# A change to a kernel

A Trainium2 kernel in raw Bass. Each change is traced through the code before it is run; then its result is given, and at the end why.

## The inputs

From the reference program:

~~~python
D_MODEL = 1024
BATCH = 1
SEQ = 256
DEPTH = 2
MEM_LEN = 256
HEAD_DIM = 64
ROPE_THETA = 500000.0
ROPE_DIM = HEAD_DIM // 4
NORM_EPS = 1e-5
POOL_WINDOWS = (2, 4, 8, 16)
POOL_GROUPS = 4
POOL_GROUP_DIM = D_MODEL // 16
POOL_DIM = POOL_GROUPS * POOL_GROUP_DIM
MOBA_HEADS = (D_MODEL - POOL_DIM) // HEAD_DIM
MOBA_DIM = MOBA_HEADS * HEAD_DIM
MOBA_BLOCK = 256
MOBA_TOPK = 3
MOBA_QC = 16
AB_IN = POOL_DIM + 3 * MOBA_DIM
NSA_HEADS = D_MODEL // HEAD_DIM
NSA_GROUPS = 4
NSA_HPG = NSA_HEADS // NSA_GROUPS
NSA_KV_DIM = NSA_GROUPS * HEAD_DIM
CMP_LEN = 32
CMP_STRIDE = 16
CMP_HIDDEN = 4 * HEAD_DIM
SLC_BLOCK = 64
SLC_TOPN = 16
WINDOW = 512
NSA_QC = 32
FORCE_SCORE = 1e4
C_IN = NSA_HEADS * HEAD_DIM + 6 * NSA_KV_DIM + 3 * NSA_HEADS
XA_HEADS = 4
XA_DIM = XA_HEADS * HEAD_DIM
D_FF = 2816
N_EXPERTS = 8
TOP_K = 2
D_FF_EXPERT = 3584
N_EVEN = (DEPTH + 1) // 2
N_ODD = DEPTH // 2
kernel_name = 'hybrid_pool_moba_nsa_moe_decoder'
~~~

The reference program's inputs, by name, type and shape:

~~~text
x: float32 [1, 256, 1024]
mem: float32 [1, 256, 1024]
positions: int32 [256]
norm_g: float32 [2, 3, 1024]
mem_g: float32 [1024]
final_g: float32 [1024]
w_in_ab: float32 [1, 1024, 2560]
pool_w: float32 [1, 4, 64, 64]
pool_scale: float32 [1, 256]
w_out_ab: float32 [1, 1024, 1024]
ffn_w_gate: float32 [1, 1024, 2816]
ffn_w_up: float32 [1, 1024, 2816]
ffn_w_down: float32 [1, 2816, 1024]
w_in_c: float32 [1, 1024, 2608]
cmp_pe_k: float32 [1, 32, 64]
cmp_pe_v: float32 [1, 32, 64]
cmp_k_w1: float32 [1, 2048, 256]
cmp_k_w2: float32 [1, 256, 64]
cmp_v_w1: float32 [1, 2048, 256]
cmp_v_w2: float32 [1, 256, 64]
w_out_c: float32 [1, 1024, 1024]
router_w: float32 [1, 1024, 8]
moe_w_gate: float32 [1, 8, 1024, 3584]
moe_w_up: float32 [1, 8, 1024, 3584]
moe_w_down: float32 [1, 8, 3584, 1024]
xa_wq: float32 [2, 1024, 256]
xa_wkv: float32 [2, 1024, 512]
xa_wo: float32 [2, 256, 1024]
~~~

## The kernel

This version passes the check below. Parts that the changes do not touch are left out, as marked.

~~~python
import math
from contextlib import ExitStack, contextmanager
import numpy as np
import concourse.bass as bass
from concourse import mybir
F32 = mybir.dt.float32
F32R = mybir.dt.float32r
BF16 = mybir.dt.bfloat16
I32 = mybir.dt.int32
U32 = mybir.dt.uint32
ALU = mybir.AluOpType
ACT = mybir.ActivationFunctionType
AX = mybir.AxisListType.X
P = 128
D = 1024
S = 256
TT = S // P
KD = D // P
DH = 64
# ... lines 20 to 24 left out
POOL = 256
MOBA = D - POOL
MOBA_UNITS = MOBA // 256
GROUPS = 4
# ... lines 29 to 31 left out
KV = 256
# ... lines 33 to 38 left out
ESTEP = 512
# ... lines 40 to 48 left out
SCALE = DH ** -0.5
# ... lines 50 to 53 left out
DV = DH + 1
QA0, KA0, VA0 = POOL, POOL + MOBA, POOL + 2 * MOBA
KC0, VC0, KS0 = D, D + KV, D + 2 * KV
VS0 = D + 3 * KV
VW0 = VS0 + GROUPS * DV
KW0 = VW0 + GROUPS * DV
GL0 = KW0 + KV
U_COLS = GL0 + 48
KV_COLS = 256 + 4 * DV
# ... lines 63 to 65 left out
    def value(self, sem):
        n = self.n.get(sem.name, 0)
        per = self.per.get(sem.name, 0)
        return n if self.i is None or not per else self.i * per + n
    def next(self, sem, k=1):
        self.n[sem.name] = self.n.get(sem.name, 0) + k
        return self.value(sem)
    @contextmanager
    def loop(self, eng, start, count, per):
        before = dict(self.n)
# ... lines 76 to 91 left out
def build(nc, x, mem, positions, norm_g, mem_g, final_g, w_in_ab, pool_w, pool_scale, w_out_ab,
# ... lines 93 to 96 left out
    with ctx:
        def sb(name, shape, dt=F32):
# ... lines 99 to 101 left out
        def align(name, into, to=ALIGN, off=0):
# ... lines 103 to 119 left out
        before = sb("before", [P, P], BF16)
# ... lines 121 to 168 left out
        def early(name, shape, dt=F32):
# ... lines 170 to 174 left out
        kvm = early("kvm", [P, 2, TT, KV_COLS])
        mem_x = kvm[:, :, :, :].rearrange("p l t c -> p (l t c)")[:, 0:TT * D].rearrange("p (t d) -> p t d", t=TT)
        kvm_v = kvm[:, :, :, 256:KV_COLS].rearrange("p l t (h d) -> p l t h d", d=DV)
# ... lines 178 to 190 left out
        v_heads = u[:, :, VA0:VA0 + 12 * DV].rearrange("p t (h d) -> p t h d", d=DV)
        align("before_attention", trunk)
        attention = ExitStack()
        att = attention.enter_context(nc.sbuf_tensor("att", [P, 6144], F32))
# ... lines 195 to 199 left out
        probs = [att[:, 4608:6144], att[:, 1536:3072]]
        moba_qT = att[:, 0:1536].rearrange("p (i j s) -> p i j s", i=MOBA_UNITS, j=2)
        moba_kT = att[:, 3072:4608].rearrange("p (i j s) -> p i j s", i=MOBA_UNITS, j=2)
        nsa_probs = [att[:, 4608:6144], att[:, 3072:4608]]
# ... lines 204 to 209 stand in the diff
        vbd = late[0:8 * NCMP, 0:1024].rearrange("p (g h d) -> p g h d", g=2, h=8)
        rt_c = late[:, 1024:2048].rearrange("p (j t h r) -> p j t h r", j=4, t=TT, h=16)
# ... lines 212 to 214 left out
        x_pT = late[:, 0:2048].rearrange("p (k c) -> p k c", k=4)
        x_qT = u[:, 0, D:D + 512].rearrange("p (j s) -> p j s", j=2)
        x_kT = [kvm[:, layer, :, 0:256] for layer in range(2)]
# ... lines 218 to 240 left out
        ps = ctx.enter_context(nc.psum_tensor("ps", [P, 8, 512], F32))
# ... lines 242 to 248 left out
        act_turn_full, act_turn_done = sem("act_turn_full"), sem("act_turn_done")
        dve_turn_full, dve_turn_done = sem("dve_turn_full"), sem("dve_turn_done")
        scores_ready, nmax_ready, probs_ready = sem("scores_ready"), sem("nmax_ready"), sem("probs_ready")
        two_nmax_ready = sem("two_nmax_ready")
        pv_full, pv_done = sem("pv_full"), sem("pv_done")
# ... lines 254 to 372 left out
        def like(dst, src):
            if len(dst.shape) == 4:
                return src.rearrange("p (g h d) -> p g h d", g=2, h=4)
            return by_head(src) if len(dst.shape) == 3 else src
        def prob_of(buf, causal_, tt):
            if causal_ and tt == 0:
                return buf[:, 0:512].rearrange("p (c k) -> p c k", c=4)
            at = 512 if causal_ else tt * 1024
# ... lines 381 to 386 stand in the diff
        def by_dve(causal_, tt, kc):
            return (tt, kc) == (1, 0) if causal_ else kc == 0
# ... lines 389 to 395 left out
        def _(sp):
            t = Tally()
            def load(slot, dsts_srcs, depth):
# ... lines 399 to 404 left out
                for dst, src in dsts_srcs(slot):
                    sp.dma_start(dst, src).then_inc(weights_ready[slot], 16)
# ... lines 407 to 461 left out
            def expert(slot, kind, step, e):
                def of(w):
                    return w[0, bass.ds(e, 1)].rearrange("e r c -> (e r) c")
                if kind == "d":
                    dst = slot_rows(slot, 4)
                    src = of(moe_w_down)[step * ESTEP:(step + 1) * ESTEP, :].rearrange("(k p) n -> p k n", p=P)
                else:
                    dst = slot_cols(slot, ESTEP)
                    src = cols(of(moe_w_gate if kind == "g" else moe_w_up), step * ESTEP, ESTEP)
                sp.dma_start(dst, src).then_inc(weights_ready[slot], 16)
# ... lines 472 to 490 left out
        def _(pool):
# ... lines 492 to 538 left out
            pool.wait_ge(pv_done, 2 * (MOBA_UNITS + 1))
            for rounds_ in range(NE - 1, 2 * NE - 1, TT):
                pool.dma_start(results[rounds_ * P:(rounds_ + TT) * P, :], x[0]).then_inc(results_filled, 16)
            pool.wait_ge(pv_done, 2 * (MOBA_UNITS + 1 + 2 + 8))
# ... lines 543 to 578 left out
        def _(pe):
# ... lines 580 to 636 left out
            def project(n, fresh=None, needs=None, after={}, between=None):
                each = span(n) // n
                b = [acc(tt) for tt in range(TT)]
                for q, ks in enumerate([range(k, min(k + each, KD)) for k in range(0, KD, each)]):
                    if fresh is not None:
                        pe.wait_ge(hT_lo_ready, fresh + ks[-1] // 2 + 1)
# ... lines 643 to 645 left out
                              (k - ks[0]) * n, n, k == 0, k == KD - 1) for tt in range(TT) for k in ks]
                    split_part(terms, acc_full[0] if ks[-1] == KD - 1 else None, weights_used if q == 0 else None,
# ... lines 648 to 654 stand in the diff
                    st = split_part.k % F_STAGES
                    split_part.k += 1
                    for k in range(4 * q, 4 * q + 4):
                        if k % 2 == 0:
                            pe.wait_ge(hT_lo_ready, fresh + k // 2 + 1)
                        for pr in range(2):
                            w = f_w_hi[:, st, (k % 4) * 256 + pr * P:(k % 4) * 256 + (pr + 1) * P]
                            one = pe.matmul(ps[:, b[pr], 0:S], w, hT_hi[:, k, :], start=(k == 0), stop=False, skip_group_check=True)
                            if k == pr == 0:
                                one.then_inc(weights_used, 1)
                            pe.matmul(ps[:, b[pr], 0:S], w, hT_lo[:, k, :], start=False, stop=False, skip_group_check=True)
                    if q == 0:
                        turn_half(xs, 1, x_before)
                    pe.wait_ge(f_lo_ready, t.value(f_lo_ready))
                    for pr in range(2):
                        for k in range(4 * q, 4 * q + 4):
                            mm = pe.matmul(ps[:, b[pr], 0:S], f_w_lo[:, st, (k % 4) * 256 + pr * P:(k % 4) * 256 + (pr + 1) * P],
                                           hT_hi[:, k, :], start=False, stop=(k == KD - 1), skip_group_check=True)
                        if q == 1 and pr == 0:
# ... lines 674 to 679 stand in the diff
                split_part.k += 2
                for c in range(2):
# ... lines 682 to 716 left out
            def turn(blocks, full, done, b, width=P, rows_=P):
                if b in (4, 5):
                    bank_free(full, done)
                for j, blk in enumerate(blocks):
                    mm = pe.transpose(ps[0:width, b, j * rows_:(j + 1) * rows_], blk, ident[0:rows_, 0:rows_])
                mm.then_inc(full, 1)
                t.next(full)
            def act_turn(blocks, width=P, rows_=P):
                turn(blocks, act_turn_full, act_turn_done, 4, width, rows_)
# ... lines 726 to 751 left out
            def turn_probs(a, buf, is_causal, between=None, only=None, last=False):
                for tt, kc in blocks_of(is_causal)[slice(0, None) if only is None else only]:
                    if between is not None and (tt, kc) == (1, 0):
                        between()
                    pe.wait_ge(probs_ready, 2 * a + tt + 1)
                    pr = prob_of(buf, is_causal, tt)
                    blocks = [pr[:, c, kc * P:(kc + 1) * P] for c in range(4)]
                    if last and tt == kc == 1:
                        turn(blocks, act_turn_full, act_turn_done, 0)
                    elif by_dve(is_causal, tt, kc):
                        dve_turn(blocks)
                    else:
# ... lines 764 to 772 stand in the diff
                        pe.wait_ge(pv_done, t.value(pv_full) - 1)
                    mine = [(j, kc) for j, (at, kc) in enumerate(blocks) if at == tt]
                    for c in range(4):
# ... lines 776 to 782 stand in the diff
            def keep_going(bank, n):
                for _ in range(n):
                    pe.matmul(ps[:, bank, :], zeros[:, 0:DH].bitcast(BF16), zeros[:, :].bitcast(BF16), start=True, stop=True,
# ... lines 786 to 797 stand in the diff
                keep_going(6, 10)
                x_turned[layer] = t.value(act_turn_full) + 1
                turn_probs(a, x_probs, False, lambda: keep_going(6, 3))
                y = t.value(xT_full)
                def turn_y(tt):
                    if layer == tt == 0:
                        keep_going(3, 3)
                    pe.wait_ge(heads_ready, t.next(heads_ready))
                    pe.wait_ge(act_turn_done, t.value(act_turn_full))
                    pe.wait_ge(dve_turn_done, t.value(dve_turn_full))
                    for n in range(2):
# ... lines 809 to 815 stand in the diff
                           lambda: turn_y(1))
# ... lines 817 to 846 left out
            for pr in range(2):
                for g in (2 * pr, 2 * pr + 1):
                    at = (g % 2) * DH
                    for st in range(TT):
                        mm = pe.matmul(ps[at:at + DH, 6, pr * S:(pr + 1) * S], u[:, st, g * DH:(g + 1) * DH], band[:, g, st, :],
                                       start=(st == 0), stop=(st == TT - 1), skip_group_check=True)
            mm.then_inc(pooled_full, 1)
            def first_k():
# ... lines 855 to 861 stand in the diff
                for pr in range(2):
                    for j in range(2):
                        half = slice(j * DH, (j + 1) * DH)
                        mm = pe.matmul(ps[half, 7, pr * S:(pr + 1) * S], pw[half, pr, :], pooled[half, pr, :], start=True, stop=True,
                                       skip_group_check=True)
                mm.then_inc(pooled_full, 1)
            pe.wait_ge(roped, 1)
            def moba_turn(i):
                act_turn(pairs_of((QA0 + i * 256, QA0 + i * 256 + P)))
                dve_turn(pairs_of((KA0 + i * 256, KA0 + i * 256 + P)))
            def moba_scores(i, between=None):
# ... lines 873 to 903 stand in the diff
                    after={0: lambda: moba_y(2)})
            fresh = t.value(xT_full)
            project(512, after={1: lambda: turn_half(xs, 0, x_before)})
            cross(0, fresh)
            fresh = t.value(xT_full) - 2
            def bank_of(s):
                return 4 + 2 * (1 - s % 2)
            def gate_up(s, parts, fresh=None, between=None):
                for q in parts:
                    if fresh is not None:
                        pe.wait_ge(hT_lo_ready, fresh + q + 1)
# ... lines 915 to 956 left out
            fresh = t.value(xT_full)
# ... lines 958 to 993 left out
            def compressed():
# ... lines 995 to 1004 left out
                mm.then_inc(dve_turn_full, 1)
                t.next(dve_turn_full)
            def cmp_scores():
                bank_free(dve_turn_full, dve_turn_done)
                pe.wait_ge(pv_done, t.value(pv_full))
# ... lines 1010 to 1020 left out
                mm.then_inc(dve_turn_full, 1)
# ... lines 1022 to 1026 left out
            def cmp_weighted():
                pe.wait_ge(act_turn_done, t.value(act_turn_full))
                for p in range(2):
                    for tt in range(TT):
                        pe.wait_ge(pv_done, t.value(pv_full) - 1)
                        pe.matmul(ps[:, 6 + tt, :], pcT[:, p, tt * P:(tt + 1) * P],
                                  vbd[:, p, :, :].rearrange("p h d -> p (h d)"), start=True, stop=True).then_inc(pv_full, 1)
                        t.next(pv_full)
            nsa = scores.k
            def nsa_scores(a, between=None):
                p, hp, br = a // 4, a // 2 % 2, a % 2
# ... lines 1038 to 1044 stand in the diff
                at = m // 2 * 512 + m % 2 * P
                y_turn(pairs_of((at, at + 256)))
# ... lines 1047 to 1052 left out
            pe.wait_ge(act_turn_done, t.value(act_turn_full))
            pe.wait_ge(dve_turn_done, t.value(dve_turn_full))
# ... lines 1055 to 1063 left out
            pe.wait_ge(act_turn_done, q1)
# ... lines 1065 to 1077 left out
            pe.wait_ge(act_turn_done, q2)
            pe.wait_ge(dve_turn_done, k1)
# ... lines 1080 to 1086 left out
            pe.wait_ge(act_turn_done, q3)
# ... lines 1088 to 1104 left out
            fresh = t.value(xT_full)
# ... lines 1106 to 1126 left out
            logits(6).then_inc(dve_turn_full, 1)
# ... lines 1128 to 1133 left out
            pe.matmul(ps[:, b, NE:2 * NE], before[:, :], member[:, 1, :], start=False, stop=True).then_inc(dve_turn_full, 1)
# ... lines 1135 to 1262 left out
        def _(sc_):
            t = Tally()
            def step(ins):
                ins.then_inc(act_step, 1)
# ... lines 1267 to 1273 stand in the diff
            def high(slot, q, width=PART, at=None):
                at = q * PART if at is None else at
                n = t.value(f_hi_ready)
                if t.i is not None or n >= F_STAGES:
                    sc_.wait_ge(f_part_used, n - F_STAGES + 1)
                sc_.activation(f_w_hi[:, high.k % F_STAGES, 0:width], ring[:, slot % RING, at:at + width],
                               ACT.Copy).then_inc(f_hi_ready, 1)
                t.next(f_hi_ready)
                high.k += 1
# ... lines 1283 to 1313 left out
            def exps(a, buf, is_causal, between=None, scale=None, two_first=None):
                for tt in range(TT):
                    if tt and between is not None:
                        between()
                    keys = P if is_causal and tt == 0 else S
                    pr = prob_of(buf, is_causal, tt)
                    if tt or two_first is None:
                        sc_.wait_ge(nmax_ready, 2 * a + tt + 1)
                    else:
                        sc_.wait_ge(two_nmax_ready, two_first)
                    for c in range(4):
                        if tt == 0 and c == 2 and two_first is not None:
                            sc_.wait_ge(nmax_ready, 2 * a + 1)
                        ins = sc_.activation(pr[:, c, :], ps[:, 2 * tt + c // 2, c % 2 * keys:(c % 2 + 1) * keys], ACT.Exp,
                                             bias=nmax[:, a % 2, 4 * tt + c:4 * tt + c + 1],
                                             scale=1.0 if scale is None else scale[:, tt:tt + 1])
                    ins.then_inc(probs_ready, 1)
            def turn_probs(to, is_causal, last=False):
                for k, (tt, kc) in enumerate(blocks_of(is_causal)):
# ... lines 1333 to 1339 stand in the diff
            def k_stands(layer):
                sc_.wait_ge(act_turn_full, t.next(act_turn_full))
                sc_.activation(x_kT[layer], ps[:, 4, :].rearrange("p (j s) -> p j s", j=2), ACT.Copy, scale=SCALE).then_inc(act_turn_done, 1)
            def cross(layer, slot, then=None):
# ... lines 1344 to 1356 left out
                sc_.activation(x_qT[:, 0, :], ps[:, (c - 1) % 2, 0:S], ACT.Copy).then_inc(acc_free[0], 1)
                sc_.activation(first_table[:, :], half_pi[:, :], ACT.Exp)
# ... lines 1359 to 1365 stand in the diff
                    sc_.wait_ge(xT_full, t.next(xT_full))
                    sc_.activation(hT_hi[:, 6:8, tt * P:(tt + 1) * P], ps[:, 4 + tt, 0:2 * P].rearrange("p (k s) -> p k s", k=2),
                                   ACT.Copy).then_inc(hT_hi_ready, 1)
# ... lines 1369 to 1384 left out
            for src in (pool_scale[0].rearrange("(k p) -> k p", p=P),
                        cmp_pe_k[0].rearrange("(j r) d -> j (r d)", r=2), cmp_pe_v[0].rearrange("(j r) d -> j (r d)", r=2)):
                sc_.dma_start(other_rows[rows_at:rows_at + src.shape[0], :], src).then_inc(rows_loaded, 16)
# ... lines 1388 to 1410 left out
            sc_.activation(cos[:, :, :], red[:, 1], ACT.Sin, scale=-1.0, bias=half_pi[:, 0:1]).then_inc(tables_ready, 1)
# ... lines 1412 to 1431 left out
            k_stands(0)
            take(kv_pieces(1, 0), m_rstd[:, 0:1])
            def moba_q(i):
                turned_block(moba_qT[:, i, :, :].rearrange("p j s -> p (j s)"), scale=SCALE)
# ... lines 1436 to 1454 stand in the diff
            arrived(8)
            for q in range(4):
# ... lines 1457 to 1475 left out
            def silus(s):
                for tt in range(TT):
                    sc_.activation(sgate[:, tt * FSTEP:(tt + 1) * FSTEP], ps[:, bank_of(s) + tt, 0:FSTEP], ACT.Silu,
                                   scale=rstd[:, tt:tt + 1]).then_inc(silu_ready, 1)
            def save_turned(s):
                sc_.wait_ge(turned, t.next(turned))
                sc_.activation(aT_hi[:, s % 2, :], ps[:, bank_of(s), :], ACT.Copy).then_inc(aT_hi_ready, 1)
# ... lines 1483 to 1549 left out
            def nsa_exps(a, between=None):
                exps(4 + a, nsa_probs[a % 2], True, between)
            gelu(0)
            nsa_q(0)
# ... lines 1554 to 1580 stand in the diff
            y_high(y_rows(3))
            high(MOE_FIRST - 4, 3)
# ... lines 1583 to 1597 left out
            def high_e(slot, parts=range(PARTS)):
                for q in parts:
# ... lines 1600 to 1604 left out
                    sc_.activation(w_hi[:, high_e.k % STAGES, :], raw(slot, q), ACT.Copy).then_inc(hi_ready, 1)
# ... lines 1606 to 1608 left out
            def scale_tokens(tt):
                sc_.wait_ge(tokens_gained, tt + 1)
                sc_.activation(h[:, tt, :], h[:, tt, :], ACT.Copy, scale=rstd[:, tt:tt + 1]).then_inc(tokens_ready, 1)
            def save_x():
                sc_.wait_ge(gathered, t.next(gathered))
                sc_.activation(x_hi[:, :, :].rearrange("p (b a) c -> p b (a c)", b=2), ps[:, 2:4, :], ACT.Copy).then_inc(x_hi_ready, 1)
            def save_down():
                sc_.activation(result[:, :].rearrange("p (c n) -> p c n", c=2), ps[:, 0:2, :], ACT.Copy).then_inc(result_ready, 1)
            def e_save_turned():
                sc_.wait_ge(e_turned, t.next(e_turned))
                sc_.activation(a_hi[:, :, :].rearrange("p a b -> p (a b)"), ps[:, 6, :], ACT.Copy).then_inc(a_hi_ready, 1)
            def expert(slots, first_=False, last_=False):
                for s in range(ESTEPS):
# ... lines 1622 to 1629 left out
                    if s == 5 and last_:
                        sc_.wait_ge(selT_full, t.next(selT_full))
                        sc_.activation(selT[:, :], ps[:, 7, 0:S], ACT.Copy).then_inc(selT_ready, 1)
# ... lines 1633 to 1656 left out
            for c in range(2):
                sc_.wait_ge(last_full[c], 1)
                sc_.activation(out_hi[:, c * 512:(c + 1) * 512], ps[:, c, :], ACT.Copy).then_inc(last_hi_ready, 1)
# ... lines 1660 to 1670 left out
            for tt in range(TT):
                sc_.wait_ge(gained, tt + 1)
                sc_.wait_ge(last_rstd_ready, tt + 1)
                sc_.activation(h[:, tt, 0:512], h[:, tt, 0:512], ACT.Copy, scale=rstd[:, tt:tt + 1]).then_inc(out_ready[0], 1)
# ... lines 1675 to 1677 left out
        def _(ve):
            t = Tally()
            def step(ins):
                ins.then_inc(dve_step, 1)
                ve.wait_ge(dve_step, t.next(dve_step))
# ... lines 1683 to 1689 stand in the diff
            def low(slot, q, width=PART, at=None):
                at = q * PART if at is None else at
                if slot != low.slot:
                    low.slot, low.ended = slot, t.value(f_hi_ready)
                ve.wait_ge(f_hi_ready, t.next(f_hi_ready))
                st = low.k % F_STAGES
                ve.tensor_tensor(f_w_lo[:, st, 0:width], ring[:, slot % RING, at:at + width],
                                 f_w_hi[:, st, 0:width].bitcast(F32), ALU.subtract).then_inc(f_lo_ready, 1)
                low.k += 1
# ... lines 1699 to 1741 left out
                        if j and q == min(1, len(widths(n)) - 1):
                            take(pieces(j - 1, 1), rstd[:, 1:2], low.ended)
# ... lines 1744 to 1751 stand in the diff
                    if by is not None and tt == 0:
                        for par, stands in enumerate((two_nmax_ready, nmax_ready)):
                            two = mine[:, 2 * par:2 * par + 2]
                            step(ve.tensor_reduce(two, ps[:, par, :].rearrange("p (j k) -> p j k", j=2), AX, ALU.max, negate=True))
                            ve.tensor_scalar(two, two, by[:, 0:1], None, ALU.mult).then_inc(stands, 1)
                        continue
                    ins = ve.tensor_reduce(mine.rearrange("p (b j) -> p b j", b=2),
                                           ps[:, 2 * tt:2 * tt + 2, 0:2 * keys].rearrange("p b (j k) -> p b j k", j=2), AX, ALU.max,
                                           negate=True)
                    if by is not None:
                        step(ins)
                        ins = ve.tensor_scalar(mine, mine, by[:, tt:tt + 1], None, ALU.mult)
                    ins.then_inc(nmax_ready, 1)
# ... lines 1765 to 1781 stand in the diff
                    step(ve.reciprocal(by, got[:, :, DH]))
                    if gate_of is not None:
                        now = coef[:, 4 * tt:4 * tt + 4]
                        step(ve.tensor_tensor(now.rearrange("p (b j) -> p b j", b=2), by.rearrange("p (b j) -> p b j", b=2),
                                              gate_of(tt), ALU.mult))
                        by = now
                    by = by.rearrange("p (b j) -> p b j", b=2).unsqueeze(3).to_broadcast([P, 2, 2, DH])
                    got = got[:, :, 0:DH].rearrange("p (b j) d -> p b j d", b=2)
                    if gate_of is None or fresh:
                        ve.tensor_tensor(dst_of(tt), got, by, ALU.mult).then_inc(pv_done, 1)
                        ve.wait_ge(pv_done, t.value(pv_full))
                        if each is not None:
                            ve.nop().then_inc(heads_ready, 1)
                            each(tt)
                    else:
                        ve.tensor_tensor(branch[:, tt], got, by, ALU.mult).then_inc(pv_done, 1)
                        ve.wait_ge(pv_done, t.value(pv_full))
                        step(ve.tensor_tensor(dst_of(tt), dst_of(tt), branch[:, tt], ALU.add))
# ... lines 1800 to 1809 left out
            def in_pairs(cols):
                return cols.rearrange("p (j b d) -> p b j d", j=2, b=2)
            def cross(layer, slot, then=None):
                low(slot, 0)
                turn_half(3 * layer + 1, 0)
                parts = t.value(f_hi_ready) - 1
                low(slot, 1)
# ... lines 1817 to 1829 stand in the diff
                    ve.wait_ge(hT_hi_ready, t.next(hT_hi_ready))
# ... lines 1831 to 1847 left out
            ve.wait_ge(dve_turn_done, 1)
# ... lines 1849 to 1902 left out
            def weighted_pools():
                ve.wait_ge(pooled_full, 2)
# ... lines 1905 to 1935 stand in the diff
            y_low(slice(6, 8))
# ... lines 1937 to 2010 left out
            def split_kv():
                for v in range(2):
                    ve.wait_ge(kv_split, v + 1)
                    for f in range(2):
                        src = ps[:, 4 + v, :].rearrange("p (g n j) -> p (g n) j", g=GROUPS, n=16)
# ... lines 2016 to 2023 left out
            for m in (1, 3):
                turned_block(qcT[:, m, :, :].rearrange("p j s -> p (j s)"), scale=SCALE)
            ve.wait_ge(acc_free[0], 18)
            ve.wait_ge(acc_free[1], 18)
            for c0 in (KS0, KW0):
                v = u[:, :, c0:c0 + KV].rearrange("p t (h d) -> p t h d", d=DH)
                rotate(rt_c, v[:, :, :, 0:HALF], v[:, :, :, HALF:ROPE], v[:, :, :, 0:HALF], v[:, :, :, HALF:ROPE], 4)
            ve.wait_ge(act_turn_full, 15)
            v = u[:, :, 0:D].rearrange("p t (h d) -> p t h d", d=DH)
            rotate(rt_c, v[:, :, :, 0:HALF], v[:, :, :, HALF:ROPE], v[:, :, :, 0:HALF], v[:, :, :, HALF:ROPE], 16)
            ve.nop().then_inc(roped, 1)
            def nsa_k(p):
                turned_block(nsa_kT[:, p, :, :].rearrange("p b s -> p (b s)"))
            def compressed():
                ve.wait_ge(dve_turn_full, t.next(dve_turn_full))
# ... lines 2039 to 2046 left out
                ve.nop().then_inc(dve_turn_done, 1)
                ve.nop().then_inc(cmp_kv_ready, 1)
            def cmp_shift():
                ve.wait_ge(dve_turn_full, t.next(dve_turn_full))
# ... lines 2051 to 2054 left out
                ins.then_inc(dve_turn_done, 1)
                ve.wait_ge(dve_turn_done, t.value(dve_turn_full))
# ... lines 2057 to 2070 left out
            def nsa_result(a):
                p, hp, br = a // 4, a // 2 % 2, a % 2
                def dst(tt):
                    return u[:, tt, p * 512:(p + 1) * 512].rearrange("p (b h d) -> p b h d", b=2, h=4)[:, :, 2 * hp:2 * hp + 2, :]
                def gate_of(tt):
# ... lines 2076 to 2079 left out
            def cmp_result():
                for p in range(2):
                    for tt in range(TT):
                        ve.wait_ge(pv_full, t.next(pv_full))
# ... lines 2084 to 2088 left out
                        ins.then_inc(pv_done, 1)
                ve.wait_ge(pv_done, t.value(pv_full))
                ve.nop().then_inc(heads_ready, 2)
            ve.wait_ge(gates_ready, 1)
            nsa_k(0)
# ... lines 2094 to 2126 stand in the diff
            nsa_result(7)
            low(MOE_FIRST - 4, 1)
            low(MOE_FIRST - 4, 2)
            y_low(y_rows(3))
# ... lines 2131 to 2148 left out
            ve.wait_ge(dve_turn_full, t.next(dve_turn_full))
# ... lines 2150 to 2161 left out
            ve.wait_ge(dve_turn_full, t.next(dve_turn_full))
# ... lines 2163 to 2294 left out
~~~

## The check

Each version is built for the chip and then run in the instruction-level simulator with its race detector on. The run must end, and the outputs must be finite and agree with the reference within bounds. A version can fail by a data race, a semaphore race, a deadlock, NaN or inf, wrong values, a read of memory that it has not written, or a refusal by the build. The simulator fills memory that was never written with NaN and refuses most reads of bytes that still belong to an earlier tile.

## Change 1, to the kernel above

~~~diff
--- before.py
+++ after.py
@@ -204,6 +204,7 @@
         nsa_qT = att[:, 0:2048].rearrange("p (m j s) -> p m j s", m=4, j=2)
         nsa_kT = att[:, 2048:3072].rearrange("p (g b s) -> p g b s", g=2, b=2)
         pT = flat_band[:, 0:1536].rearrange("p (k c) -> p k c", k=3)
+        MOBA_OTHER, NSA_OTHER = (KA0, KA0 + 512), (VC0, KW0)
         pcT = flat_band[0:8 * NCMP, 1536:2048].rearrange("p (g s) -> p g s", g=2)
         X = flat_band[:, :].rearrange("p (v f g n j) -> p v f g n j", v=2, f=2, g=GROUPS, n=16)
         late = h[:, :, :].rearrange("p t d -> p (t d)")
@@ -381,6 +382,17 @@
             return buf[:, at:at + 1024].rearrange("p (c k) -> p c k", c=4)
         def slot_of(is_causal, k):
             return k if is_causal else (k + 2) % 4
+        def home(other, k):
+            if other is None:
+                return pT[:, k, :]
+            return u[:, k, other[0]:other[0] + 512] if k < 2 else u[:, :, other[1]:other[1] + 256]
+        def home_block(other, k, c):
+            if other is None or k < 2:
+                return home(other, k)[:, c * P:(c + 1) * P]
+            return u[:, c // 2, other[1] + c % 2 * P:other[1] + (c % 2 + 1) * P]
+        def from_bank(bank, dst, n, rows_=P):
+            src = ps[0:rows_, bank, 0:n]
+            return src.rearrange("p (t c) -> p t c", t=2) if len(dst.shape) == 3 else src
         def blocks_of(causal_):
             return [(tt, kc) for tt in range(TT) for kc in range(TT) if not causal_ or kc <= tt]
         TWO_BLOCKS, LAST_BLOCK = slice(0, 2), slice(2, 3)
@@ -648,7 +660,7 @@
                                between if q == 0 else None)
                     if q in after:
                         after[q]()
-            def turned_q(fresh):
+            def turned_q(fresh, beside=None):
                 b = [acc(pr) for pr in range(2)]
                 for q in range(2):
                     pe.wait_ge(f_hi_ready, t.next(f_lo_ready))
@@ -674,6 +686,8 @@
                             mm.then_inc(acc_full[0], 1)
                     mm.then_inc(f_part_used, 1)
                     t.next(f_part_used)
+                    if q == 0 and beside is not None:
+                        beside()
             def by_columns(hi_of, lo_of, bank_of, full, start, needs=None, insert=None, early=None):
                 pe.wait_ge(f_lo_ready, t.next(f_lo_ready, 2))
                 st = [(split_part.k + k) % F_STAGES for k in range(2)]
@@ -764,9 +778,9 @@
                         act_turn(blocks)
                     turn_probs.stand[a, tt] = (t.value(act_turn_full), t.value(dve_turn_full))
             turn_probs.stand = {}
-            def weighted(a, to, v_of, is_causal, halfway=None):
+            def weighted(a, to, v_of, is_causal, halfway=None, tts=range(TT)):
                 blocks = blocks_of(is_causal)
-                for tt in range(TT):
+                for tt in tts:
                     pe.wait_ge(act_turn_done, turn_probs.stand[a, tt][0])
                     pe.wait_ge(dve_turn_done, turn_probs.stand[a, tt][1])
                     if t.value(pv_full) >= 2:
@@ -776,7 +790,7 @@
                         if tt == 1 and c == 2 and halfway is not None:
                             halfway()
                         for n, (j, kc) in enumerate(mine):
-                            mm = pe.matmul(ps[:, 6 + tt, c * DV:(c + 1) * DV], to[:, slot_of(is_causal, j), c * P:(c + 1) * P], v_of(c // 2, c % 2, kc),
+                            mm = pe.matmul(ps[:, 6 + tt, c * DV:(c + 1) * DV], to(slot_of(is_causal, j), c), v_of(c // 2, c % 2, kc),
                                            start=(n == 0), stop=(n == len(mine) - 1))
                     mm.then_inc(pv_full, 1)
                     t.next(pv_full)
@@ -786,12 +800,15 @@
                               skip_group_check=True)
             def half_of(par):
                 return slice(par * DH, (par + 1) * DH)
-            def turn_k(layer):
-                act_turn([kvm[:, layer, tt, pr * P:(pr + 1) * P] for pr in range(2) for tt in range(TT)])
+            def keys_of(layer):
+                return [kvm[:, layer, tt, pr * P:(pr + 1) * P] for pr in range(2) for tt in range(TT)]
+            def second_k():
+                pe.wait_ge(pv_done, t.value(pv_full))
+                turn(keys_of(1), dve_turn_full, dve_turn_done, 7)
             def cross(layer, fresh):
                 def q_stands(j):
                     pe.wait_ge(acc_free[j], acc.n[j])
-                turned_q(fresh)
+                turned_q(fresh, second_k if layer == 0 else None)
                 a = scores.k
                 scores(lambda par, j: x_qT[half_of(par), j, :], lambda par, j: x_kT[layer][half_of(par), j, :], False,
                        q_stands=q_stands)
@@ -809,7 +826,7 @@
                         mm = pe.transpose(ps[:, 4 + tt, n * P:(n + 1) * P], u[:, tt, n * P:(n + 1) * P], ident[:, :])
                     mm.then_inc(xT_full, 1)
                     t.next(xT_full)
-                weighted(a, x_pT, lambda par, j, kc: kvm_v[:, layer, kc, 2 * j + par, :], False, lambda: turn_y(0))
+                weighted(a, lambda k, c: x_pT[:, k, c * P:(c + 1) * P], lambda par, j, kc: kvm_v[:, layer, kc, 2 * j + par, :], False, lambda: turn_y(0))
                 at = [slice(tt * P, (tt + 1) * P) for tt in range(TT)]
                 by_columns(lambda k, tt: hT_hi[:, 6 + k, at[tt]], lambda k, tt: hT_lo[:, 6 + k, at[tt]], lambda tt, c: acc(tt),
                            acc_full, True, lambda tt: pe.wait_ge(hT_lo_ready, y + tt + 1), lambda: turn_half(xs, 0, x_before),
@@ -855,7 +872,7 @@
                 for tt in range(TT):
                     pe.wait_ge(acc_free[tt], 6)
                 turned_stand()
-                turn_k(0)
+                act_turn(keys_of(0))
             project(512, after={1: first_k})
             def pool_weights():
                 pe.wait_ge(pooled_ready, 1)
@@ -873,31 +890,36 @@
                 pe.wait_ge(act_turn_done, i + 2)
                 pe.wait_ge(dve_turn_done, i + 2)
                 scores(lambda par, j: moba_qT[half_of(par), i, j, :], lambda par, j: moba_kT[half_of(par), i, j, :], True, between)
-            def moba_weighted(i):
-                weighted(i, pT, lambda par, j, kc: v_heads[:, kc, 4 * i + 2 * j + par, :], True)
+            def moba_weighted(i, tts=range(TT)):
+                weighted(i, lambda k, c: home_block(MOBA_OTHER if i == 1 else None, k, c),
+                         lambda par, j, kc: v_heads[:, kc, 4 * i + 2 * j + par, :], True, tts=tts)
             def moba_y(i):
                 y_turn(pairs_of((QA0 + i * 256, QA0 + i * 256 + P)))
             turned_stand()
             y_turn.stand = t.value(xT_full)
             moba_turn(0)
             moba_turn(1)
-            pool_weights()
             x_stands()
             moba_scores(0)
             moba_turn(2)
-            moba_scores(1)
+            moba_scores(1, pool_weights)
             turn_probs(0, probs[0], True, only=TWO_BLOCKS)
-            moba_scores(2, lambda: turn_probs(0, probs[0], True, only=LAST_BLOCK))
-            turn_k(1)
-            keep_going(6, 10)
+            def first_rows():
+                turn_probs(0, probs[0], True, only=LAST_BLOCK)
+                moba_weighted(0, [0])
+            moba_scores(2, first_rows)
+            turn_probs(1, probs[1], True, only=TWO_BLOCKS)
             pe.wait_ge(pooled_ready, 2)
-            moba_weighted(0)
-            turn_probs(1, probs[1], True)
+            moba_weighted(0, [1])
+            turn_probs(1, probs[1], True, only=LAST_BLOCK)
+            moba_weighted(1, [0])
+            turn_probs(2, probs[0], True, only=slice(0, 1))
             moba_y(0)
-            moba_weighted(1)
-            turn_probs(2, probs[0], True, last=True)
+            moba_weighted(1, [1])
+            turn_probs(2, probs[0], True, only=slice(1, 3), last=True)
+            moba_weighted(2, [0])
             moba_y(1)
-            moba_weighted(2)
+            moba_weighted(2, [1])
             pe.wait_ge(probs_ready, 2 * MOBA_UNITS)
             y = t.value(xT_full)
             project(512, needs=[(yT_lo_ready, 1)] + [(hT_lo_ready, y - 1 + i) for i in range(MOBA_UNITS)],
@@ -1038,7 +1060,7 @@
                 scores(lambda par, j: nsa_qT[half_of(par), 2 * p + hp, j, :], lambda par, j: nsa_kT[half_of(par), p, br, :], True, between)
             def nsa_weighted(a):
                 p, br = a // 4, a % 2
-                weighted(nsa + a, pT, lambda par, j, kc: v_heads[:, kc, 4 * br + 2 * p + par, :], True)
+                weighted(nsa + a, lambda k, c: home_block(None, k, c), lambda par, j, kc: v_heads[:, kc, 4 * br + 2 * p + par, :], True)
             def nsa_probs_turn(a, only=None):
                 turn_probs(nsa + a, nsa_probs[a % 2], True, only=only, last=a == 7)
             def nsa_y(m):
@@ -1267,7 +1289,7 @@
                 sc_.wait_ge(act_step, t.next(act_step))
             def turned_block(dst, n=512, rows_=P, scale=1.0, bank=4):
                 sc_.wait_ge(act_turn_full, t.next(act_turn_full))
-                sc_.activation(dst, ps[0:rows_, bank, 0:n], ACT.Copy, scale=scale).then_inc(act_turn_done, 1)
+                sc_.activation(dst, from_bank(bank, dst, n, rows_), ACT.Copy, scale=scale).then_inc(act_turn_done, 1)
             def arrived(slot, loads=1):
                 w = weights_ready[slot % RING]
                 sc_.wait_ge(w, t.next(w, 16 * loads))
@@ -1333,7 +1355,7 @@
                     if not is_causal and (tt, kc) == (0, 1):
                         t.next(act_turn_full)
                     elif not by_dve(is_causal, tt, kc):
-                        turned_block(to[:, slot_of(is_causal, k), :], bank=0 if last and tt == kc == 1 else 4)
+                        turned_block(to(slot_of(is_causal, k)), bank=0 if last and tt == kc == 1 else 4)
             def y_high(ks):
                 sc_.wait_ge(xT_full, t.next(xT_full))
                 sc_.activation(hT_hi[:, ks, :], ps[:, 5, :].rearrange("p (k s) -> p k s", k=2), ACT.Copy).then_inc(hT_hi_ready, 1)
@@ -1359,7 +1381,7 @@
                 high(slot + 1, 1)
                 sc_.wait_ge(rstd_ready, t.next(rstd_ready))
                 exps(3 + 9 * layer, x_probs, False, scale=rstd, two_first=layer + 1)
-                turn_probs(x_pT, False)
+                turn_probs(lambda k: x_pT[:, k, :], False)
                 if then is not None:
                     then()
                 for tt in range(TT):
@@ -1436,19 +1458,19 @@
             moba_q(0)
             moba_q(1)
             exps(0, probs[0], True, lambda: moba_q(2))
-            exps(1, probs[1], True, lambda: turned_block(pT[:, 0, :]))
-            turned_block(pT[:, 2, :])
-            k_stands(1)
+            exps(1, probs[1], True, lambda: turned_block(home(None, 0)))
+            turned_block(home(None, 2))
+            exps(2, probs[0], True, lambda: turned_block(home(MOBA_OTHER, 0)))
+            turned_block(home(MOBA_OTHER, 2))
+            turned_block(home(None, 0))
+            y_high(slice(2, 4))
             sc_.wait_ge(pooled_ready, 2)
             sc_.activation(hT_hi[:, 0:2, :], u[:, 0:2, 0:S], ACT.Copy).then_inc(yT_hi_ready, 1)
-            exps(2, probs[0], True)
-            turn_probs(pT, True)
-            y_high(slice(2, 4))
             arrived(7)
             high(7, 0)
-            turn_probs(pT, True, last=True)
+            turned_block(home(None, 2), bank=0)
+            high(7, 1)
             y_high(slice(4, 6))
-            high(7, 1)
             high(7, 2)
             y_high(slice(6, 8))
             high(7, 3)
@@ -1554,27 +1576,27 @@
             nsa_exps(0, lambda: nsa_q(1))
             nsa_exps(1)
             gelu(1)
-            turn_probs(pT, True)
+            turn_probs(lambda k: home(None, k), True)
             nsa_exps(2, lambda: nsa_q(2))
-            turn_probs(pT, True)
+            turn_probs(lambda k: home(None, k), True)
             nsa_exps(3, lambda: nsa_q(3))
-            turn_probs(pT, True)
+            turn_probs(lambda k: home(None, k), True)
             sc_.wait_ge(cmp_shifted, 1)
             sc_.activation(ec[:, :, :, :], sc[:, :, :, :], ACT.Exp).then_inc(cmp_exp, 1)
             nsa_exps(4)
-            turn_probs(pT, True)
+            turn_probs(lambda k: home(None, k), True)
             nsa_exps(5, lambda: turned_block(pcT[:, :, :].rearrange("p g s -> p (g s)"), rows_=8 * NCMP))
-            turn_probs(pT, True)
+            turn_probs(lambda k: home(None, k), True)
             nsa_exps(6)
-            turn_probs(pT, True)
+            turn_probs(lambda k: home(None, k), True)
             nsa_exps(7, lambda: y_high(y_rows(0)))
-            turn_probs(pT, True)
+            turn_probs(lambda k: home(None, k), True)
             y_high(y_rows(1))
             t.next(weights_ready[(MID_FIRST + len(IN_C)) % RING], 16)
             t.next(weights_ready[(MID_FIRST + len(IN_C) + 1) % RING], 16)
             arrived(MOE_FIRST - 4)
             high(MOE_FIRST - 4, 0)
-            turn_probs(pT, True, last=True)
+            turn_probs(lambda k: home(None, k), True, last=True)
             y_high(y_rows(2))
             high(MOE_FIRST - 4, 1)
             high(MOE_FIRST - 4, 2)
@@ -1683,7 +1705,7 @@
             def turned_block(dst, n=512, scale=None):
                 ve.wait_ge(dve_turn_full, t.next(dve_turn_full))
                 if scale is None:
-                    ins = ve.tensor_copy(dst, ps[:, 5, 0:n])
+                    ins = ve.tensor_copy(dst, from_bank(5, dst, n))
                 else:
                     ins = ve.tensor_scalar(dst, ps[:, 5, 0:n], scale, None, ALU.mult)
                 ins.then_inc(dve_turn_done, 1)
@@ -1744,8 +1766,10 @@
             def heads_stand():
                 ve.wait_ge(dve_step, t.value(dve_step))
                 ve.nop().then_inc(heads_ready, 1)
-            def tops(a, is_causal, by=None):
-                for tt in range(TT):
+            def tops(a, is_causal, by=None, between=None):
+                for tt in range(TT):
+                    if tt and between is not None:
+                        between()
                     keys = P if is_causal and tt == 0 else S
                     ve.wait_ge(scores_ready, 2 * a + tt + 1)
                     mine = nmax[:, a % 2, 4 * tt:4 * tt + 4]
@@ -1765,17 +1789,17 @@
             def turn_probs(to, is_causal, layer=None):
                 for k, (tt, kc) in enumerate(blocks_of(is_causal)):
                     if by_dve(is_causal, tt, kc):
-                        turned_block(to[:, slot_of(is_causal, k), :])
+                        turned_block(to(slot_of(is_causal, k)))
                     elif not is_causal and tt == 0:
                         ve.wait_ge(act_turn_full, x_turned[layer])
-                        ve.tensor_copy(to[:, slot_of(is_causal, k), :], ps[:, 4, :]).then_inc(act_turn_done, 1)
+                        ve.tensor_copy(to(slot_of(is_causal, k)), ps[:, 4, :]).then_inc(act_turn_done, 1)
             def y_low(ks):
                 t.next(xT_full)
                 ve.wait_ge(hT_hi_ready, t.next(hT_hi_ready))
                 ve.tensor_tensor(hT_lo[:, ks, :], ps[:, 5, :].rearrange("p (k s) -> p k s", k=2),
                                  hT_hi[:, ks, :].bitcast(F32), ALU.subtract).then_inc(hT_lo_ready, 1)
-            def weighted(dst_of, gate_of=None, fresh=False, each=None):
-                for tt in range(TT):
+            def weighted(dst_of, gate_of=None, fresh=False, each=None, tts=range(TT)):
+                for tt in tts:
                     ve.wait_ge(pv_full, t.next(pv_full))
                     got = by_head(ps[:, 6 + tt, 0:4 * DV], DV)
                     by = rinv[:, 4 * tt:4 * tt + 4]
@@ -1817,13 +1841,16 @@
                 add_both(1, parts)
                 low(slot + 1, 0)
                 turn_half(3 * layer + 1, 1)
+                if layer == 0:
+                    ve.wait_ge(dve_turn_full, t.next(dve_turn_full))
+                    ve.tensor_scalar(x_kT[1], from_bank(7, x_kT[1], 512), SCALE, None, ALU.mult).then_inc(dve_turn_done, 1)
                 root()
                 others(1)
                 b = acc(1, f_part_used, parts + 2)
                 ve.tensor_copy(x_qT[:, 1, :], ps[:, b, 0:S]).then_inc(acc_free[1], 1)
                 tops(3 + 9 * layer, False, rstd)
                 low(slot + 1, 1)
-                turn_probs(x_pT, False, layer)
+                turn_probs(lambda k: x_pT[:, k, :], False, layer)
                 if then is not None:
                     then()
                 def y_lows(tt):
@@ -1905,31 +1932,32 @@
                 for pr in range(2):
                     ins = ve.tensor_scalar(pooled[:, pr, :], ps[:, 7, pr * S:(pr + 1) * S], pscale[:, pr:pr + 1], None, ALU.mult)
                 ins.then_inc(pooled_ready, 1)
-            def moba_result(i):
-                weighted(lambda tt: in_pairs(u[:, tt, QA0 + i * 256:QA0 + (i + 1) * 256]))
+            def moba_result(i, tt):
+                weighted(lambda tt: in_pairs(u[:, tt, QA0 + i * 256:QA0 + (i + 1) * 256]), tts=[tt])
             def moba_k(i):
                 turned_block(moba_kT[:, i, :, :].rearrange("p j s -> p (j s)"))
             moba_k(0)
             moba_k(1)
             tops(0, True)
             moba_k(2)
-            tops(1, True)
-            weighted_pools()
+            tops(1, True, between=weighted_pools)
+            turned_block(home(None, 1))
+            tops(2, True, between=lambda: moba_result(0, 0))
+            turned_block(home(MOBA_OTHER, 1))
+            moba_result(0, 1)
+            heads_stand()
+            moba_result(1, 0)
+            y_low(slice(2, 4))
+            moba_result(1, 1)
+            heads_stand()
+            turned_block(home(None, 1))
             ve.wait_ge(yT_hi_ready, 1)
             ve.tensor_tensor(hT_lo[:, 0:2, :], u[:, 0:2, 0:S], hT_hi[:, 0:2, :].bitcast(F32), ALU.subtract).then_inc(yT_lo_ready, 1)
-            turn_probs(pT, True)
-            tops(2, True)
-            moba_result(0)
-            heads_stand()
-            turn_probs(pT, True)
-            y_low(slice(2, 4))
-            moba_result(1)
-            heads_stand()
-            turn_probs(pT, True)
+            moba_result(2, 0)
+            ve.wait_ge(act_turn_full, 10)
+            low(7, 0)
             y_low(slice(4, 6))
-            ve.wait_ge(act_turn_full, 11)
-            low(7, 0)
-            moba_result(2)
+            moba_result(2, 1)
             heads_stand()
             low(7, 1)
             low(7, 2)
@@ -2094,33 +2122,33 @@
             tops(4, True)
             tops(5, True)
             nsa_k(1)
-            turn_probs(pT, True)
+            turn_probs(lambda k: home(None, k), True)
             tops(6, True)
             compressed()
             nsa_result(0)
-            turn_probs(pT, True)
+            turn_probs(lambda k: home(None, k), True)
             tops(7, True)
             cmp_shift()
             nsa_result(1)
-            turn_probs(pT, True)
+            turn_probs(lambda k: home(None, k), True)
             tops(8, True)
             nsa_result(2)
-            turn_probs(pT, True)
+            turn_probs(lambda k: home(None, k), True)
             cmp_weigh()
             tops(9, True)
             nsa_result(3)
-            turn_probs(pT, True)
+            turn_probs(lambda k: home(None, k), True)
             tops(10, True)
             cmp_result()
             nsa_result(4)
-            turn_probs(pT, True)
+            turn_probs(lambda k: home(None, k), True)
             tops(11, True)
             y_low(y_rows(0))
             nsa_result(5)
-            turn_probs(pT, True)
+            turn_probs(lambda k: home(None, k), True)
             y_low(y_rows(1))
             nsa_result(6)
-            turn_probs(pT, True)
+            turn_probs(lambda k: home(None, k), True)
             y_low(y_rows(2))
             ve.wait_ge(act_turn_full, 36)
             low(MOE_FIRST - 4, 0)
~~~

### Trace

1. Hunks in order.
 - Set-up adds `MOBA_OTHER, NSA_OTHER`; the second is unused in the print. `home`, `home_block` and `from_bank` give a second home for turned probabilities in `u`.
 - PE: `turned_q` gets `beside`. `weighted` takes a callable `to` and `tts`. `turn_k` becomes `keys_of` plus `second_k`, which turns layer 1 keys into bank 7 on `dve_turn_full`. The MoBA order is interleaved per row tile.
 - ACT: `k_stands(1)` goes, and MoBA copies are listed one by one.
 - DVE: `tops` gets `between`, `weighted` gets `tts`, `cross` copies the layer 1 keys when `layer == 0`, and the MoBA order is rewritten. `wait_ge(act_turn_full, 11)` becomes 10. The NSA calls only change form.

2. Addresses of the second home. KA0 = 256 + 768 = 1024. `home(MOBA_OTHER, 0)` is u[:,0,1024:1536], block 1 is u[:,1,1024:1536], and block 2 is u[:,:,1536:1792]. VA0 = 1792, so the values are untouched. The raw keys there are read by `moba_turn(0..2)`; every new write follows a wait on a later PE turn, and matmuls complete in program order. Do the block shapes agree? `from_bank` splits 512 columns as t=2, c=256, so column block c lands at t=c//2, offset c%2*128. `home_block` reads exactly `u[:, c // 2, other[1] + c % 2 * P ...]`. These agree.

3. Bank 6 and 7 reuse. `first_rows` runs `moba_weighted(0, [0])` into bank 6 before `pe.wait_ge(pooled_ready, 2)`. Bank 6 held the pooled sums, but `pool_weights` runs earlier, between the tiles of scores(1), and opens with `pe.wait_ge(pooled_ready, 1)`. Bank 7 is written by `moba_weighted(0, [1])`, which stands after the wait for 2. That closes both banks.

4. MoBA turn counts. ACT turns: key turn 1, queries 2, 3, 4, probs 0: 5, 6, probs 1: 7, 8, probs 2: 9, 10. ACT consumes: 5 inside exps(1), 6, 7 inside exps(2), 8, 9, then 10 from bank 0. DVE turns for the (1,0) blocks are 5, 6, 7. DVE takes 5 after tops(1), 6 after tops(2), 7 before the pooled low part. The orders match.

5. Can the interleaving block? PE in scores(2) issues tile 0, then `first_rows`. It needs probs_ready for (0, tile 1), turn 5 copied by ACT after exps(1) tile 0, and nothing from tops(2) tile 1. DVE in tops(2) takes tile 0, then `moba_result(0, 0)`, which needs pv_full 1 from `first_rows`. PE then issues tile 1 once exps(1) tile 1 is done, whose maxima DVE gave in tops(1). No cycle appears. For pv, `moba_weighted(1, [0])` starts at pv_full 2 and waits pv_done 1, when bank 6 has been read.

6. Overwriting `home(None, 0)` for head group 2: ACT writes it after turn 9, issued after `moba_weighted(0, [1])` on PE. All readers are complete. `home(None, 1)` is written after DVE turn 7, later still. The bank 5 hand-over between `y_turn` and `dve_turn` rests on lines left out.

7. `second_k`: `pe.wait_ge(pv_done, t.value(pv_full))` waits for 6, so DVE has finished bank 7. The copy to `x_kT[1]` follows `dve_turn_full`, and overwrites the raw keys that the transposes have read. DVE reaches it after `low(slot + 1, 0)`, while PE issues it after q=0, which needs no DVE work behind the copy. Both sides meet. The operand is a PSUM read and an SBUF write by DVE, which is legal.

8. The key turn for layer 1 leaves `act_turn_full`. Which waits use absolute numbers of it? One was edited: 11 to 10. Two printed waits were not: `ve.wait_ge(act_turn_full, 15)` before the rotation of u[:, :, 0:D], and `ve.wait_ge(act_turn_full, 36)` before `low(MOE_FIRST - 4, 0)`.

9. Count for the first, before the change: MoBA ends at 11 (10 plus the layer 1 key turn). Cross 0 adds the two kc=1 blocks, since `by_dve` takes kc == 0, giving 13. DVE takes `for m in (1, 3)` of qcT, so m = 0 and 2 fall to ACT in lines left out, giving 15. That is exactly the wait: both unrotated query turns are read before u is rotated in place. After the change: 10, 12, 14.

10. Does the second constant confirm the count? From 15, ACT has `nsa_q(0)` to `nsa_q(3)`, four, giving 19. Eight NSA probability sets with two ACT blocks each give 35. The pcT turn gives 36. So 36 was the exact number of the last turn, the bank 0 one with `last=a == 7`, just as 11 was in MoBA. The new total is 35. The two constants support the same census.

11. Follow the wait for 15. DVE stands there with the value at 14. The fifteenth ACT turn is now the first rotated query turn `nsa_q(0)`. It needs the rotated queries, announced by `ve.nop().then_inc(roped, 1)`, which is behind the blocked wait on the same in-order queue. PE's wait for `roped` in that phase is in lines left out, but the turn is of rotated queries, so it has to precede it. PE waits on DVE, and DVE waits on PE.

12. If PE did get past that point, the wait for 36 remains. DVE would stand at 35 before `low(MOE_FIRST - 4, 0)`. The next ACT turns are the cross 1 probabilities, which need scores, maxima and split weights that DVE produces after this wait. The value never reaches 36. This second cycle does not need the unseen `roped` line.

13. Could a new increment make up the one lost? The `second_k` turn increments `dve_turn_full`, and its copy increments `dve_turn_done`. No added line increments `act_turn_full`. The PE waits q1, q2, q3 and k1 are names, so they may follow the tally, but the two DVE numbers do not.

14. Weighing. The MoBA reordering, the second home and bank 7 trace clean in the printed lines. The stale absolute counts bind on every schedule: 14 against 15, then 35 against 36. No earlier race was found. The forecast is a hang in the second layer, with DVE waiting for ever on `act_turn_full`.

Verdict before the run: it deadlocks (chance of passing: 5 in 100).

### Result

The version deadlocked.

~~~text
DeadlockException: Deadlock detected!
simulate(): machine quiescent with 23 timeline(s) still parked — deadlock:
  core 0 I-156: parked on SemWait { wait: SyncWait { sync_type: semaphore, id: 118, ant_name: Some("weights_used"), wait_mode: sem_ge_imm, wait_value: Some(41), wait_reg: None }, receive_overhead_ns: 0 }
  core 0 I-2679: parked on SemWait { wait: SyncWait { sync_type: semaphore, id: 133, ant_name: Some("roped"), wait_mode: sem_ge_imm, wait_value: Some(2), wait_reg: None }, receive_overhead_ns: 12 }
  core 0 I-573: parked on SemWait { wait: SyncWait { sync_type: semaphore, id: 128, ant_name: Some("pv_done"), wait_mode: sem_ge_imm, wait_value: Some(28), wait_reg: None }, receive_overhead_ns: 8 }
  core 0 I-6800: parked on SemWait { wait: SyncWait { sync_type: semaphore, id: 119, ant_name: Some("act_turn_full"), wait_mode: sem_ge_imm, wait_value: Some(15), wait_reg: None }, receive_overhead_ns: 8 }
[cut]
~~~

## Trying a fix

Steps 8 to 11 found it: I-6800 waits for `act_turn_full` 15 with 14 possible, and I-2679, likely PE, waits for `roped` 2. Step 12 finds the same slip at 36. Each number must drop by one. The message is cut after I-6800.

~~~diff
--- before.py
+++ after.py
@@ -2057,5 +2057,5 @@
                 v = u[:, :, c0:c0 + KV].rearrange("p t (h d) -> p t h d", d=DH)
                 rotate(rt_c, v[:, :, :, 0:HALF], v[:, :, :, HALF:ROPE], v[:, :, :, 0:HALF], v[:, :, :, HALF:ROPE], 4)
-            ve.wait_ge(act_turn_full, 15)
+            ve.wait_ge(act_turn_full, 14)
             v = u[:, :, 0:D].rearrange("p t (h d) -> p t h d", d=DH)
             rotate(rt_c, v[:, :, :, 0:HALF], v[:, :, :, HALF:ROPE], v[:, :, :, 0:HALF], v[:, :, :, HALF:ROPE], 16)
@@ -2151,5 +2151,5 @@
             turn_probs(lambda k: home(None, k), True)
             y_low(y_rows(2))
-            ve.wait_ge(act_turn_full, 36)
+            ve.wait_ge(act_turn_full, 35)
             low(MOE_FIRST - 4, 0)
             nsa_result(7)
~~~

With 14 the rotation still follows both unrotated query turns, and `roped` can reach 2. With 35 DVE still waits for the last NSA turn, the one in bank 0. Both counts now equal their census. The remaining risks are an absolute count in left-out lines and a second fault in the parts of the kernel that the hang kept from running. The layer 1 keys, ordered now by `dve_turn_done`, are the likeliest place. Chance of passing: 86 in 100.

The patched version passed the check.

The pass agrees with the corrected counts: the hang is gone and no second fault showed, though the patched version was not run on a chip. The patch cures the fault, because each wait names the same turn as before, and it gives up no overlap and no part of the change. The 35 was not tested alone. That I-2679 belongs to PE rests on a left-out line, as the try's "likely" says.

## Why change 1 failed

A wait on an absolute value must be reachable without work that depends on what is queued behind that wait. Before the change the layer 1 key turn stood in the ACT count, so both literals named turns that could still come. The change lowered only the 11. A chip would hang too; the Trainium skill's page on debugging hangs names unsatisfiable semaphore waits as a cause.

The trace in hindsight. Steps 8 to 11 decided it. Recounted, 10, 12, 14 and 35 hold. Step 13 is false in "No added line increments `act_turn_full`": the added `act_turn(keys_of(0))` does, as do added `turn_probs` calls; the net is one turn fewer. Step 11 rested on a left-out PE wait for `roped`, and the message bears it out. Step 9 inferred the ACT turns of qcT from left-out lines; the pass with 14 supports it. Step 12's second fault was never reached, and the patched version has 35 there. Step 6's doubt about the bank 5 hand-over is met by the passing simulator run only.

To carry over. When a change adds, removes or moves an increment of a counting semaphore, recount every later wait on a literal value of each semaphore whose count it shifts, the matching `done` semaphores included, and check whether the next increment depends on the engine that waits.
